# A change to a kernel

A Trainium2 kernel in raw Bass. Each change is traced through the code before it is run; then its result is given, and at the end why.

## The inputs

From the reference program:

~~~python
D_MODEL = 2048
BATCH = 1
SEQ = 256
DEPTH = 2
N_MIXERS = 2
N_RET_LAYERS = (DEPTH + 1) // 2
N_POOL_LAYERS = DEPTH // 2
EPS = 1e-6
N_RET_HEADS = 8
RET_QK_DIM = D_MODEL
RET_V_DIM = 2 * D_MODEL
RET_HEAD_QK = RET_QK_DIM // N_RET_HEADS
RET_HEAD_V = RET_V_DIM // N_RET_HEADS
RET_GATE_DIM = RET_V_DIM
RET_IN_COLS = 2 * RET_QK_DIM + RET_V_DIM + RET_GATE_DIM
RET_CHUNK = 128
ROPE_BASE = 10000.0
POOL_WIDTH = 2 * D_MODEL
POOL_WINDOWS = (2, 4, 8, 16)
POOL_GROUPS = len(POOL_WINDOWS)
POOL_GROUP_DIM = POOL_WIDTH // POOL_GROUPS
DEPTH_2 = 1
CHUNK = 64
PLE_DIM = 256
DN_HEADS = 16
DN_HEAD_DIM = 128
DN_WIDTH = DN_HEADS * DN_HEAD_DIM
SHORT_CONV = 4
CONV_CH = D_MODEL
CONV_KERNEL = 31
N_BRANCHES = 2
IN_SIZES = (3 * DN_WIDTH,
            DN_WIDTH,
            DN_HEADS,
            DN_HEADS,
            2 * CONV_CH,
            CONV_CH,
            N_BRANCHES * D_MODEL)
IN_COLS = sum(IN_SIZES)
_drawn_inputs = setup_inputs
def setup_inputs(seed=0):
    out = dict(first_inputs(seed))
    for name, value in second_inputs(seed + 1).items():
        if name != "x":
            out[name + "_2"] = value
    return out
def setup_inputs(seed=0):
    import zlib
    import numpy as np
    out = dict(_drawn_inputs(seed))
    spreads = {}
    factors = {'pool_b_grp': 8.0, 'b_gate_2': 8.0, 'b_dw_2': 3.751, 'ln_g_2': 2.978, 'ln_b_2': 8.0}
    for name, (base, spread) in spreads.items():
        noise = np.random.default_rng([zlib.crc32(name.encode()), seed]).standard_normal(out[name].shape)
        drawn = base * np.exp(spread * noise) if base else spread * noise
        out[name] = __import__('jax').numpy.asarray(drawn.astype(out[name].dtype))
    for name, factor in factors.items():
        out[name] = (out[name] * factor).astype(out[name].dtype)
    return out
~~~

## The kernel

This version passes the check below. Parts that the changes do not touch are left out, as marked.

~~~python
from collections import namedtuple
from contextlib import ExitStack
import concourse.bass as bass
import numpy as np
from concourse import mybir
F32 = mybir.dt.float32
F32R = mybir.dt.float32r
ALU = mybir.AluOpType
ACT = mybir.ActivationFunctionType
AX = mybir.AxisListType
P = 128
SEQ = 256
NT = SEQ // P
DM = 2048
# ... lines 15 to 18 left out
RING = 4
K16 = DM // (KPC * P)
K32 = 2 * K16
RET_HEADS = 8
# ... lines 23 to 31 left out
LONG = 31
BLK = 32
ROWS = BLK // 4
LV = 34
TRI, REC = 5, 5
M1, TU, M2, UP, FIN = range(1, TRI + 1)
VN0, ST, R1, VN1, O1 = range(1, REC + 1)
SUMS = ("11", "T1", "T3", "T2", "22", "21", "T4")
SUM_BANK = {"11": 4, "T1": 5, "T3": 7, "T2": 6, "22": 2, "21": 0, "T4": 1}
PLACES = ("11", "12", "21", "22")
PLACE_AFTER = {"11": "12", "12": "22", "22": "21", "21": "11"}
JOIN = 6
def pool_out():
    plain = lambda b, ks: [(b, k) for k in ks]
    out = plain(0, range(2, 12)) + plain(1, range(2, 10))
    mixed = iter(plain(0, range(12, 16)) + plain(1, (10, 11)))
    for n, w in enumerate(SUMS):
        out += [(0, w)] + ([next(mixed)] if n != 1 else [])
    out += plain(1, (12,)) + [(1, "blank")] + plain(1, range(13, 16))
    turn = len(out)
    out += plain(2, range(4, 9))
    mixed = iter(plain(2, range(9, 16)) + plain(3, range(4, 9)))
    for g, bare in ((1, (3, 4)), (2, ())):
        for n, w in enumerate(SUMS):
            out += [(g, w)] + ([next(mixed)] if n not in bare else [])
    out += plain(3, (9,)) + [(3, "blank")] + plain(3, range(10, 13)) + [(3, "blank")] + plain(3, range(13, 16))
    return out, turn
# ... lines 59 to 75 stand in the diff
RO_PLAN, RO_TURN = ret_out()
RO_QUADS = ((0, 0), (1, 0))
RO_LAST = [max(x for x, (g, w) in enumerate(RO_PLAN) if w == "T4" and RO_QUADS[g][0] == pair) for pair in range(2)]
Stage = namedtuple("Stage", "plan quads last turn at first mixes pairs tiles")
def blanks(stage, x):
    n = x + 1
    while n < len(stage.plan) and stage.plan[n][1] == "blank":
        n += 1
    return n - x - 1
def pool_place(g, w):
    at = w
    for _ in range(g):
        at = PLACE_AFTER[at]
    return PLACES.index(at)
R_PER, R_N = 3 * K16, RET_HEADS
RO_PER, RO_N = 2 * K32, 2
P_PER, P_N = 4 * K16 + 2 * (GDIM // (KPC * P)), GROUPS
D_PER, D_N = 4 * K16, 4
G_PER, G_N = 5 * K16, 4
Y_PER, Y_N = 2 * K16, 4
O_PER, O_N = 2 * K16, 2
E_PER = RING
E_REAL = 2
BLANK = E_PER - E_REAL
R_AT = 0
RO_AT = R_AT + R_PER * R_N
P_AT = RO_AT + len(RO_PLAN)
PO_AT = P_AT + P_PER * P_N
# ... lines 104 to 123 left out
RO = Stage(RO_PLAN, RO_QUADS, RO_LAST, RO_TURN, RO_AT, 0, 0, 0, (12,))
PO = Stage(PO_PLAN, PO_QUADS, PO_LAST, PO_TURN, PO_AT, 2, 1, 2, (0, 4))
# ... lines 126 to 148 left out
def build(nc, dram):
    with ExitStack() as outer:
# ... lines 151 to 180 left out
        with ExitStack() as s:
# ... lines 182 to 213 left out
            with ExitStack() as r:
                row = sb(r, "row", [P, DM])
# ... lines 216 to 311 left out
        cum_rows = nc.dram_tensor("cum_rows", [NT, DN_HEADS, P], F32).ap()
        e_rows = nc.dram_tensor("e_rows", [P, E_REAL, NT, NB], F32).ap()
        diag_in = nc.dram_tensor("diag_in", [P // BLK, NT * HG, BLK, BLK], F32).ap()
        diag_out = nc.dram_tensor("diag_out", [P // BLK, NT * HG, BLK, BLK], F32).ap()
        block = outer.enter_context(nc.Block())
        con_in, cols_in, rot_in, mask_in = (sem(n) for n in "con_in cols_in rot_in mask_in".split())
        x_in = [sem(f"x_in{n}") for n in range(5)]
        raw_in = [sem(f"raw_in{n}") for n in range(RING)]
        hi_done = sem("hi_done")
        lo_done = sem("lo_done")
        multiplied = sem("multiplied")
        t_ps, t_hi, t_lo = sem("t_ps"), sem("t_hi"), sem("t_lo")
        row_sq = [sem(f"row_sq{n}") for n in range(6)]
        row_sum, row_ms, row_rstd, rows_sb = sem("row_sum"), sem("row_ms"), sem("row_rstd"), sem("rows_sb")
        rot_scaled, fn_t = sem("rot_scaled"), sem("fn_t")
        const_set, warm = sem("const_set"), sem("warm")
        h_out = sem("h_out")
        stored = sem("stored")
        rope_t, rope_done, qkT_ps, qkT_sb, sT_ps, sT_sb, v_sb, o_ps = (
            sem(n) for n in "rope_t rope_done qkT_ps qkT_sb sT_ps sT_sb v_sb o_ps".split())
        bst_done, rrs_done, on_sb, z_sb, oz_sb = (
            sem(n) for n in "bst_done rrs_done on_sb z_sb oz_sb".split())
        pu_lo, pu_sb, pool_step, rrow_in, pz_sb, mix_hi, mix_lo, pb_in, mz_add, mz_sb, pb_used = (
            sem(n) for n in ("pu_lo pu_sb pool_step rrow_in pz_sb mix_hi mix_lo pb_in mz_add mz_sb "
                             "pb_used").split())
        row_in = sem("row_in")
# ... lines 338 to 343 stand in the diff
        p1_sb, p1_sb_0 = rope_done, 2 * R_N
        joined, joined_0 = bst_done, 2 * NT * R_N
        ba_in, small_hi, small_lo, ba_ps, beta_sb, ad_sb, ea_sb, sp_a, gl_sb, cum_sb = (
            sem(n) for n in ("ba_in small_hi small_lo ba_ps beta_sb ad_sb ea_sb sp_a gl_sb "
                             "cum_sb").split())
        piece_ps, high_sb, sum_sb, conv0_sb, conv_tap, kqv_sb, dt_sub, dt_sb, sq_sb, sqn_sb, en_sb, gk_sb = (
            sem(n) for n in "piece_ps high_sb sum_sb conv0_sb conv_tap kqv_sb dt_sub dt_sb sq_sb sqn_sb en_sb gk_sb".split())
        scratch_out, dt_in, xn_in, u_in = (sem(n) for n in "scratch_out dt_in xn_in u_in".split())
        ee_sb, e_out = (sem(n) for n in "ee_sb e_out".split())
        inv_t, inv_done, esq_sb = (sem(n) for n in "inv_t inv_done esq_sb".split())
        k_ps, a_ps, a_sb, t0_sb, tri_ps, m1_sb, tu_sb, iu_sb, fin_sb = (
            sem(n) for n in ("k_ps a_ps a_sb t0_sb tri_ps m1_sb tu_sb iu_sb "
                             "fin_sb").split())
        q_ps, qk_ps, qk_sb, v_turned, vb_sb, ke_sb, rec_ps, rec_sb, vb1_sb, o1_sb = (
            sem(n) for n in "q_ps qk_ps qk_sb v_turned vb_sb ke_sb rec_ps rec_sb vb1_sb o1_sb".split())
        o1s_sb, osq_sb, omean_sb, ors_sb, zd_sb, od_sb = (
            sem(n) for n in "o1s_sb osq_sb omean_sb ors_sb zd_sb od_sb".split())
        bg_in, bg1_in, sgb_sb, g_read, wl_set, zb_sb, gate_add, ga_sb, fn_t2 = (
            sem(n) for n in "bg_in bg1_in sgb_sb g_read wl_set zb_sb gate_add ga_sb fn_t2".split())
        long_tap = [sem(f"long_tap{c}") for c in range(QT)]
        zt_sb = sem("zt_sb")
        ut_ps, up_sb, scaled_sb, scaled_add, part_sb = (
            sem(n) for n in "ut_ps up_sb scaled_sb scaled_add part_sb".split())
        def by_act(k):
            return k % 5 in (2, 4)
# ... lines 369 to 385 left out
                             "ep_sb out_sb").split())
        def half(bank, c):
            return PS[:, bank + c // 2, (c % 2) * SEQ:(c % 2 + 1) * SEQ]
        def wide(b):
            return PS[:, 4 - 4 * b:8 - 4 * b]
        def held(y):
            return 2 if y == 0 else y
        def pieces(y):
            return (slice(2, 4), slice(0, 1), slice(1, 2)) if y == 2 else (slice(0, 2), slice(2, 3), slice(3, 4))
        def steps_before(i, b):
            return sum(2 * (g + 5) for g in range(i)) + b * (i + 5)
        def heads(bank):
            return PS[:, bank:bank + 2].rearrange("p t (h n) -> p t h n", h=HG)
        def even_blocks(v):
            return v.rearrange("p t (b two m) -> p (t b) two m", two=2, m=BLK)[:, :, 0]
        def flat(v):
            return v[:].rearrange("p t h n -> p t (h n)")
        def scalar_of(v, i, t, h):
            return v[:, t, bass.ds(i * HG + h, 1)]
        def mixing():
            return [junk[:, v].rearrange("p t n -> p (t n)").rearrange("p (a n) -> p a n", n=SEQ)
                    for v in range(2)]
        def loaded(eng, g, w):
            m = pool_place(g, w)
            loads = sum(pool_place(n, v) == m for n in range(g + 1) for v in PLACES)
            eng.wait_ge(quad_in[m], quad_in_0[m] + 16 * loads)
# ... lines 412 to 418 stand in the diff
        def _(sp):
            x = dram["x"].rearrange("(t p) n -> p t n", p=P)
            def chunk(q, s):
                sp.wait_ge(lo_done, q * RING + (s + 1))
                sp.dma_start(raw[:, s].rearrange("p k n -> p (k n)"), dram["stream"][q * RING + s]).then_inc(raw_in[s], 16)
            def piece(u):
                sp.dma_start(xT[:, 4 * u:4 * u + 4], dram["xT"][:, 4 * u:4 * u + 4]).then_inc(x_in[u], 16)
            def masks(lo, hi):
                sp.dma_start(dmask[:, lo:hi], dram["dmask"][:, lo:hi]).then_inc(mask_in, 16)
            piece(0)
            sp.dma_start(cols[:], dram["cols"]).then_inc(cols_in, 16)
            for u in range(RING):
                chunk(0, u)
            piece(1)
            for j in range(RING, 6 * RING):
                chunk(j // RING, j % RING)
                if j in (5, 7):
                    piece((j - 1) // 2)
                if 8 <= j < 12:
                    u = j - 8
                    sp.dma_start(H[:, :, u * NB:(u + 1) * NB], x[:, :, u * NB:(u + 1) * NB]).then_inc(x_in[4], 16)
                if j == 12:
                    sp.dma_start(rot[:], dram["rot"]).then_inc(rot_in, 16)
                if j == 13:
                    sp.dma_start(con[:], dram["con"]).then_inc(con_in, 16)
                if j in (14, 16, 18, 20):
                    masks(j - 14, j - 12)
            with sp.Fori(6, RO_AT // RING) as i:
                for s in range(RING):
                    chunk(i, s)
            def quad_load(stage, g, w):
                m = pool_place(stage.first + g, w)
                row = dram["stream"][stage.at + stage.plan.index((g, SUMS[PLACES.index(w)]))]
                sp.dma_start(quad[:, m].rearrange("p k n -> p (k n)"), row).then_inc(quad_in[m], 16)
            def out_chunks(stage, start, tiles_done):
                q = stage.at // RING
                for x, (g, w) in enumerate(stage.plan):
                    if w in SUMS or w == "blank":
                        sp.wait_ge(lo_done, q * RING + (x + 1))
# ... lines 458 to 460 left out
                    if x == start:
                        sp.wait_ge(t_lo, tiles_done)
                        for v in PLACES:
                            quad_load(stage, 0, v)
                    if x >= RING:
                        g, w = stage.plan[x - RING]
                        if w in ("T3", "22", "21", "T4") and g + 1 < len(stage.quads):
                            sp.wait_ge(lo_done, q * RING + (x + 1))
                            quad_load(stage, g + 1, {"T3": "11", "22": "12", "21": "22", "T4": "21"}[w])
            out_chunks(RO, 12, (T_R + R_N) * QT)
# ... lines 471 to 473 left out
            out_chunks(PO, 17, (T_P + 8) * QT)
            def projection(q):
                for s in range(E_REAL):
                    chunk(q, s)
                for s in range(E_REAL, E_PER):
                    sp.wait_ge(lo_done, q * RING + (s + 1))
# ... lines 480 to 489 left out
            def delta_dma(i, first):
                q = i * (D_PER // RING) + (D_AT // RING + 2)
                for j in range(D_PER):
# ... lines 493 to 500 left out
                    if j == 12:
                        sp.wait_ge(sqn_sb, i * 2 + 1)
                        sp.dma_start(xi[:], dram["eye"]).then_inc(xn_in, 16)
# ... lines 504 to 528 left out
            with sp.Fori(G_AT // RING + 2, E_AT // RING) as i:
                for s in range(RING):
                    chunk(i, s)
            projection(E_AT // RING)
            with sp.Fori(PG_AT // RING, CHUNKS // RING) as i:
                for s in range(RING):
                    chunk(i, s)
            out = dram["out"].rearrange("(t p) n -> p t n", p=P)
            for t in range(NT):
                for u in range(4):
                    sp.wait_ge(out_sb, 4 * t + u + 1)
                    sp.dma_start(out[:, t, u * NB:(u + 1) * NB], eb[:, t, u * NB:(u + 1) * NB]).then_inc(stored, 16)
            sp.wait_ge(stored, 4 * NT * 16)
        @block.gpsimd
        def _(pool):
            nc.gpsimd.memset(mhalf[:], -0.5).then_inc(const_set, 1)
            nc.gpsimd.memset(epsilon[:], EPS).then_inc(const_set, 1)
            pool.wait_ge(const_set, 2)
            def row_scale(use, t=slice(0, NT)):
                pool.wait_ge(row_sum, use + 1)
                nc.gpsimd.tensor_scalar(ms[:, use, t], ssq[:, use, t], 1.0 / DM, EPS, ALU.mult, ALU.add).then_inc(row_ms, 1)
                pool.wait_ge(row_ms, use + 1)
                nc.gpsimd.tensor_tensor(rstd[:, use, t], ms[:, use, t], mhalf[:, t], ALU.pow).then_inc(row_rstd, 1)
            row_scale(M_N1)
            with pool.Fori(0, R_N) as i:
                pool.wait_ge(bst_done, i * (2 * NT) + 2 * NT)
                nc.gpsimd.tensor_tensor(rvar[:], mv[:, :, 1], epsilon[:, 0:NT], ALU.add).then_inc(rrs_done, 1)
# ... lines 556 to 561 stand in the diff
            nc.gpsimd.memset(pU[:, :, :, 0:PAD], 0.0).then_inc(const_set, 1)
            def pads():
                nc.gpsimd.memset(pS[:, :, :, 0:PAD], 0.0).then_inc(const_set, 1)
            pads()
            pool.wait_ge(rrow_in, 16)
            pool.dma_start(rrow[:], rstd_rows.rearrange("t p -> (t p)").unsqueeze(0).to_broadcast([P, SEQ])).then_inc(rrow_in, 16)
            def bias(i):
                pool.wait_ge(mix_hi, i * 2 + 2)
                pool.dma_start(pB[:], dram["pool_b"][i].to_broadcast([P, GDIM])).then_inc(pb_in, 16)
            bias(0)
            for i in range(1, P_N):
                pool.wait_ge(pb_used, i)
                pool.wait_ge(mz_sb, i * 2)
                pads()
                bias(i)
            pool.wait_ge(t_ps, (T_P + 8) * 2)
            pool.dma_start(row[:], dram["final_norm"].to_broadcast([P, DM])).then_inc(row_in, 16)
            pool.dma_start(pE[:], dram["pT"]).then_inc(row_in, 16)
            row_scale(M_FN)
            pool.wait_ge(row_ms, M_N3 + 1)
            nc.gpsimd.tensor_tensor(both[:], ms[:, M_N3], mhalf[:, 0:NT], ALU.pow).then_inc(row_rstd, 1)
            pool.dma_start(wbr[:], dram["w_ba"]).then_inc(ba_in, 16)
            pool.dma_start(dtb[:], dram["dt_bias"].to_broadcast([P, DN_HEADS])).then_inc(ba_in, 16)
            pool.dma_start(alog[:], dram["a_log"].to_broadcast([P, DN_HEADS])).then_inc(ba_in, 16)
            pool.dma_start(wcv[:], dram["w_conv"]).then_inc(ba_in, 16)
            pool.dma_start(fold[:], dram["fold"]).then_inc(ba_in, 16)
# ... lines 588 to 627 left out
            pool.dma_start(wdw[:], dram["w_long"]).then_inc(bg_in, 16)
            nc.gpsimd.memset(up[:, :, 0:LONG - 1], 0.0).then_inc(const_set, 1)
            pool.dma_start(bg[:], dram["b_gate"][0].to_broadcast([P, NB])).then_inc(bg_in, 16)
            out_scale(D_N - 1)
            for n in (1, 2, 3, 4, 6, 7):
                pool.wait_ge(gate_add, n - (n == 6))
                pool.dma_start(bg[:], dram["b_gate"][n].to_broadcast([P, NB])).then_inc(bg_in, 16)
                if n == G_N:
                    pool.wait_ge(e_out, 16)
                    pool.wait_ge(zt_sb, G_N)
                    pool.dma_start(bg1[:], dram["b_gate"][n + 1].to_broadcast([P, NB])).then_inc(bg1_in, 16)
            pool.wait_ge(t_ps, (T_Y + Y_N) * 2)
            pool.dma_start(pT[:], dram["pT"]).then_inc(tail_in, 16)
            for u in range(E_REAL):
                pool.dma_start(eb[:, :, u * NB:(u + 1) * NB], e_rows[:, u]).then_inc(tail_in, 16)
            pool.dma_start(rpost[:], dram["g_post"].to_broadcast([P, DM])).then_inc(tail_in, 16)
            pool.dma_start(rple[:], dram["g_ple"].to_broadcast([P, DM])).then_inc(tail_in, 16)
# ... lines 645 to 647 left out
        def _(act):
# ... lines 649 to 656 left out
            def t_split_hi(use, dst, kt, scale, bank=6, turned=None):
                for c in range(QT):
                    act.wait_ge(t_ps, use * 2 + (c // 2 + 1))
                    piece = half(bank, c) if turned is None else turned[:, c]
                    to = dst[:, bass.ds(kt + c, 1), :].rearrange("p a n -> p (a n)")
                    if scale is None:
                        nc.scalar.copy(to, piece).then_inc(t_hi, 1)
                    else:
                        nc.scalar.activation(to, piece, ACT.Copy,
                                             scale=cols[:, bass.ds(scale(c), 1)]).then_inc(t_hi, 1)
            def squares(use, b, src, to):
                for t in range(NT):
                    if b:
                        act.wait_ge(row_sq[use], NT * (b - 1) + t + 1)
                    nc.scalar.activation(to[:, t], src[:, t], ACT.Square,
# ... lines 672 to 674 left out
            def by_token(to, bank, func, use, sem_to):
                for t in range(NT):
                    ins = nc.scalar.activation(to[:, t], PS[:, bank + t], func, scale=rstd[:, use, t:t + 1])
                ins.then_inc(sem_to, 1)
# ... lines 679 to 699 left out
                        norm1(NORM1_AT[j])
                    if first and j == 10:
                        act.wait_ge(x_in[4], 64)
                    if first and 10 <= j < 12:
                        for b in (2 * j - 20, 2 * j - 19):
                            squares(M_N1, b, quarter(H, b), XS[:, :, b * NB:(b + 1) * NB])
                    if not first and j == 5:
                        head_tail(i - 1)
                    if first and j == 18:
                        act.wait_ge(qkT_ps, 1)
                        nc.scalar.copy(qkT[:].rearrange("p a h n -> p (a h n)"),
                                       PS[:, 6:8].rearrange("p b n -> p (b n)")).then_inc(qkT_sb, 1)
                    if j == (19 if first else 15):
                        done(act, q, j)
                        act.wait_ge(row_rstd, M_N1 + 1)
                        by_token(vH, 2, ACT.Copy, M_N1, v_sb)
                    if j == (21 if first else 16):
                        act.wait_ge(sT_sb, i * 3 + 1)
                        nc.scalar.copy(sTH[:], sT).then_inc(v_sb, 1)
                done(act, q, R_PER - 1)
                by_token(zR, 4, ACT.Silu, M_N1, z_sb)
            head(0, True)
            for i in range(1, R_N):
                head(i, False)
            def quad_hi(stage, q, x):
# ... lines 725 to 730 stand in the diff
                nc.scalar.copy(whi[:, x % RING], quad_at(stage.first + g, w)).then_inc(hi_done, 1 + blanks(stage, x))
            def mixed_hi(stage, n):
                tile = stage.tiles[n]
                act.wait_ge(mix_sb, mix_sb_0 + (stage.mixes + n) * 5 + 5)
                nc.scalar.copy(aH[:, tile:tile + 4], mixing()[1]).then_inc(mix_sb_hi, 1)
            def first_product(stage, x):
                done(act, stage.at // RING, x)
                if stage.pairs or x == stage.last[1]:
                    act.wait_ge(joined, joined_0 + (stage.pairs + stage.last.index(x)) * JOIN)
                nc.scalar.copy(eE[:, 1, 0], PS[:, 4]).then_inc(p1_sb, 1)
            q = RO_AT // RING
            for x in range(len(RO_PLAN)):
                y = x + RING
                if y < len(RO_PLAN) and RO_PLAN[y][1] in SUMS:
                    quad_hi(RO, q, y)
                elif y >= len(RO_PLAN) or RO_PLAN[y][1] != "blank":
                    split_hi(q, y, blanks(RO, y))
                if x == 5:
                    head_tail(R_N - 1)
                if x == RO_MIX_HI_AT:
                    mixed_hi(RO, 0)
                if x in RO_LAST:
                    first_product(RO, x)
                for b, n in enumerate((RO_LAST[0] + 3, RO_TURN, RO_LAST[1] + 3)):
                    if x == n:
                        act.wait_ge(h_out, 2 + b + 1)
                        squares(M_N2, b, quarter(H, b), junk[:, 0])
# ... lines 758 to 762 left out
            def group(i, first):
                q = i * (P_PER // RING) + P_AT // RING
                for j in range(P_PER):
# ... lines 766 to 777 left out
                    if j + 1 in SPLIT_AT:
                        b = SPLIT_AT.index(j + 1)
# ... lines 780 to 785 left out
                        if first and b == 0:
                            act.wait_ge(row_rstd, M_N2 + 1)
                        by_token(pZ[:, :, b * NB:(b + 1) * NB], 4 + 2 * b, ACT.Silu, M_N2, pz_sb)
            def group_tail(i, w):
                t_split_hi(i * 2 + (T_P + w), oH, i * 8 + 4 * w, lambda c: i * 8 + (C_PS + 4 * w + c),
                           turned=mz_turned[:, w])
            group(0, True)
            for i in range(1, P_N):
                group(i, False)
            def norm_squares(b):
                act.wait_ge(h_out, 2 + 4 + b + 1)
                squares(M_FN, b, quarter(H, b), junk[:, 0])
            def scaled_squares(b):
                act.wait_ge(fn_t2, b + 1)
                squares(M_N3, b, quarter(H if b < 3 else XS, b), junk[:, 1])
            q = PO_AT // RING
            for x in range(len(PO_PLAN)):
                y = x + RING
                if y >= len(PO_PLAN):
                    projection_hi(EA_AT // RING - 1, y - len(PO_PLAN))
                elif PO_PLAN[y][1] in SUMS:
                    quad_hi(PO, q, y)
                elif PO_PLAN[y][1] != "blank":
                    split_hi(q, y, blanks(PO, y))
                if x in (4, 9):
                    group_tail(P_N - 1, x // 5)
                if x in MIX_HI_AT:
                    mixed_hi(PO, MIX_HI_AT.index(x))
                if x == 20:
                    act.wait_ge(row_in, 32)
                    nc.scalar.copy(pEh[:], pE[:]).then_inc(small_hi, 1)
                if x in PO_LAST:
                    first_product(PO, x)
                for n, b in ((PO_LAST[0] + 4, 0), (PO_TURN + 1, 1), (PO_LAST[1] + 4, 2)):
                    if x == n:
                        norm_squares(b)
                    if x == n + 2:
                        scaled_squares(b)
            norm_squares(3)
            scaled_squares(3)
            def norm3(u):
                t_split_hi(T_N3 + u, aH, 4 * u, lambda c: C_PRE + 4 * u + c, 6 - 2 * (u % 2))
            def projected(q, u, to, sem_to):
                done(act, q, u)
                nc.scalar.copy(to, PS[:, 2 * u:2 * u + 2]).then_inc(sem_to, 1)
            qe = EA_AT // RING
            split_hi(qe, RING)
            projected(qe, 0, eE[:, 0], ee_sb)
            norm3(0)
            split_hi(qe, RING + 1)
            projected(qe, 1, eE[:, 1], ee_sb)
            split_hi(qe, RING + 2)
            norm3(1)
            split_hi(qe, RING + 3)
            def decays():
                act.wait_ge(ad_sb, 1)
                nc.scalar.activation(beta[:], PS[:, 5, 0:64].rearrange("p (t n) -> p t n", t=NT)[:, :, 0:DN_HEADS],
                                     ACT.Sigmoid).then_inc(beta_sb, 1)
                nc.scalar.activation(sp1[:], ad[:], ACT.Abs).then_inc(sp_a, 1)
# ... lines 845 to 1004 left out
            def gate_b(b):
                act.wait_ge(gate_add, b + (G_N + 1))
                to = (sg, sg1)[b % 2]
                nc.scalar.activation(to[:], to[:], ACT.Sigmoid).then_inc(gb_sb, 1)
# ... lines 1009 to 1098 left out
        def _(dve):
            def split_lo(q, j, blank=0):
                s = j % RING
                dve.wait_ge(hi_done, q * RING + (j + 1))
                nc.vector.tensor_tensor(wlo[:, s], raw[:, s], whi[:, s].bitcast(F32),
                                        ALU.subtract).then_inc(lo_done, 1 + blank)
# ... lines 1105 to 1107 left out
            def turn(src, to, steps):
                for n in steps:
                    i, q = divmod(n, 4)
                    taken = src[i * BLK:(i + 1) * BLK].rearrange("p t (c q r) -> p t c q r", q=4, r=BLK)[:, :, :, q]
                    put = to[q * BLK:(q + 1) * BLK].rearrange("p c (t i m) -> p t c i m", t=NT, i=4)[:, :, :, i]
                    ins = nc.vector.transpose(put, taken)
                return ins
            def turn_back(src, to, steps):
                for n in steps:
                    a, i = divmod(n, 4)
                    taken = src[a * BLK:(a + 1) * BLK].rearrange("p h (t i m) -> p h t i m", t=NT, i=4)[:, :, :, i]
                    put = to[i * BLK:(i + 1) * BLK].rearrange("p t h (a r) -> p h t a r", a=4)[:, :, :, a]
                    ins = nc.vector.transpose(put, taken)
                return ins
            def t_split_lo(use, hi, lo, kt, scale, bank=6, turned=None, tiles=range(QT)):
                for c in tiles:
                    dve.wait_ge(t_hi, use * QT + (c // 2 * 2 + 2))
                    piece = half(bank, c) if turned is None else turned[:, c]
                    h = hi[:, bass.ds(kt + c, 1), :].rearrange("p a n -> p (a n)").bitcast(F32)
                    to = lo[:, bass.ds(kt + c, 1), :].rearrange("p a n -> p (a n)")
                    if scale is None:
                        nc.vector.tensor_tensor(to, piece, h, ALU.subtract).then_inc(t_lo, 1)
                    else:
                        nc.vector.scalar_tensor_tensor(out=to, in0=piece, scalar=cols[:, bass.ds(scale(c), 1)],
# ... lines 1132 to 1137 left out
            dve.sem_inc(lo_done, RING)
# ... lines 1139 to 1151 left out
            nc.vector.tensor_tensor(wlo[:, 0, 1], raw[:, 0, 1], whi[:, 0, 1].bitcast(F32), ALU.subtract).then_inc(lo_done, 1)
# ... lines 1153 to 1165 left out
            def rope(i):
# ... lines 1167 to 1169 left out
                for n, (ha, fa, hb, fb, op) in enumerate(steps):
                    if n:
                        dve.wait_ge(rope_done, i * 2 + 1)
                    nc.vector.tensor_tensor(rt[:, 0], x[:, :, :, ha], fa, ALU.mult).then_inc(rope_t, 1)
                    nc.vector.tensor_tensor(rt[:, 1], x[:, :, :, hb], fb, ALU.mult).then_inc(rope_t, 1)
                    dve.wait_ge(rope_t, i * 4 + 2 * (n + 1))
# ... lines 1176 to 1227 left out
                                                                 scalar=rstd[:, M_N1, t:t + 1],
                                                                 in1=vH[:, t].bitcast(F32), op0=ALU.mult,
                                                                 op1=ALU.subtract)
                        ins.then_inc(sT_sb, 1)
                    if j == (21 if first else 16):
                        dve.wait_ge(v_sb, i * 2 + 2)
                        nc.vector.tensor_tensor(sTL[:], sT, sTH[:].bitcast(F32), ALU.subtract).then_inc(sT_sb, 1)
                    if j == (23 if first else 19):
                        group_stats(i)
                    if not first and j == 20:
                        group_norm(i)
                if first:
                    group_norm(i)
                dve.wait_ge(z_sb, i + 1)
                dve.wait_ge(on_sb, i * NT + NT)
                nc.vector.tensor_tensor(oR[:], oR[:], zR[:], ALU.mult).then_inc(oz_sb, 1)
            head(0, True)
            for i in range(1, R_N):
                head(i, False)
            def quad_sum(g, to, v, w):
                loaded(dve, g, v)
                nc.vector.tensor_tensor(quad_at(g, to), quad_at(g, to), quad_at(g, v), ALU.add).then_inc(quad_add, 1)
            def quad_lo(stage, q, x):
                s, (g, w) = x % RING, stage.plan[x]
                g += stage.first
# ... lines 1253 to 1258 stand in the diff
                    dve.wait_ge(quad_add, added(g, "T1"))
                    quad_sum(g, "12", "22", "T3")
                    quad_sum(g, "11", "22", "T2")
                if w == "T2":
                    quad_sum(g, "11", "21", "T4")
            def mixed_lo(stage, n, step):
                whole, part = mixing()
                tile = stage.tiles[n]
                early, late = slice(0, P), slice(P, SEQ)
                at = mix_sb_0 + (stage.mixes + n) * 5
                if step == 0:
                    if n == 0:
                        done(dve, stage.at // RING, 0)
                    nc.vector.tensor_tensor(whole, oH[:, 4 * n:4 * n + 4].bitcast(F32), oL[:, 4 * n:4 * n + 4].bitcast(F32),
                                            ALU.add).then_inc(mix_sb, 1)
                if step == 1:
                    dve.wait_ge(mix_sb, at + 1)
                    def tiles(v):
                        return v.rearrange("p (k n) -> p k n", k=KPC)
                    a11, a12, a21, a22 = whole[:, 0:2, early], whole[:, 2:4, early], whole[:, 0:2, late], whole[:, 2:4, late]
                    nc.vector.tensor_tensor(tiles(part[:, 0]), a22, a21, ALU.subtract).then_inc(mix_sb, 1)
                    nc.vector.tensor_tensor(tiles(part[:, 2]), a11, a21, ALU.subtract).then_inc(mix_sb, 1)
                    dve.wait_ge(mix_sb, at + 2)
                    nc.vector.scalar_tensor_tensor(out=tiles(part[:, 1]), in0=tiles(part[:, 0]), scalar=-1.0, in1=a11,
                                                   op0=ALU.mult, op1=ALU.subtract).then_inc(mix_sb, 1)
# ... lines 1284 to 1314 left out
            q = RO_AT // RING
            for x in range(len(RO_PLAN)):
                y = x + RING
                if y < len(RO_PLAN) and RO_PLAN[y][1] in SUMS:
                    quad_lo(RO, q, y)
                elif y >= len(RO_PLAN) or RO_PLAN[y][1] != "blank":
                    split_lo(q, y, blanks(RO, y))
                if x <= 5:
                    turn_head(R_N - 1, x)
                if x in RO_MIX_AT:
                    mixed_lo(RO, 0, RO_MIX_AT.index(x))
                if x == RO_LAST[0]:
                    dve.wait_ge(x_in[4], 64)
                for pair, last in enumerate(RO_LAST):
                    if last <= x < last + 5:
                        join_products(RO, pair, x - last)
# ... lines 1331 to 1344 left out
            done(dve, q, len(RO_PLAN) - 1)
# ... lines 1346 to 1384 left out
                    nc.vector.tensor_tensor(own_size, u[:, :, 0:early], sizes, ALU.mult).then_inc(pool_step, 1)
                    nc.vector.scalar_tensor_tensor(out=u[:, :, early:], in0=u[:, :, early:], scalar=float(-POOL_WINDOWS[i]),
                                                   in1=v[:, :, PAD + early:], op0=ALU.mult, op1=ALU.add).then_inc(pool_step, 1)
                    dve.wait_ge(pool_step, at + 1)
                    nc.vector.tensor_tensor(u[:, :, 0:early], own_size, v[:, :, PAD:PAD + early], ALU.add).then_inc(pool_step, 1)
            def group(i, first):
                q = i * (P_PER // RING) + P_AT // RING
                for j in range(P_PER):
                    split_lo(q, j + RING)
                    if first and j == 1:
                        t_split_lo(T_N2 + 3, aH, aL, 12, lambda c: C_PN + 12 + c, 0)
                    if not first:
                        after_group(i - 1, j, 2)
                    for b in range(2):
                        if j == ADD_AT[b]:
                            dve.wait_ge(pu_lo, i * 2 + (b + 1))
                            u = pU[:, b, :, PAD:]
                            nc.vector.tensor_tensor(u, wide(b)[:, :, 0:SEQ], u, ALU.add).then_inc(pu_sb, 1)
                        if j in SUM_AT[b][:i + 3]:
                            window_sum(i, b, SUM_AT[b].index(j))
                        if j == SPLIT_AT[b]:
                            dve.wait_ge(mix_hi, i * 2 + (b + 1))
                            nc.vector.tensor_tensor(mL[:, b * QT:(b + 1) * QT], pU[:, b, :, PAD:],
                                                    mH[:, b * QT:(b + 1) * QT].bitcast(F32),
                                                    ALU.subtract).then_inc(mix_lo, 1)
                    if j in (35, 39):
                        w = (j - 35) // 4
                        done(dve, q, j)
                        if w == 0:
                            dve.wait_ge(pb_in, i * 16 + 16)
                        dve.wait_ge(mz_sb, i * 2 + w)
                        for t in range(NT):
                            ins = nc.vector.scalar_tensor_tensor(out=mz[:, t], in0=PS[:, 2 * w + t],
                                                                 scalar=cols[:, bass.ds(i * NT + (C_WIN + t), 1)],
                                                                 in1=pB[:, w * NB:(w + 1) * NB], op0=ALU.mult,
                                                                 op1=ALU.add)
                        ins.then_inc(mz_add, 1)
                        dve.wait_ge(pz_sb, i * 2 + (w + 1))
                        dve.wait_ge(mz_add, i * 2 + (w + 1))
                        gate = pZ[:, :, w * NB:(w + 1) * NB]
                        nc.vector.tensor_tensor(gate, mz[:], gate, ALU.mult).then_inc(mz_sb, 1)
                dve.sem_inc(pb_used, 1)
            group(0, True)
            for i in range(1, P_N):
                group(i, False)
            def by_final_norm(b):
                dve.wait_ge(row_in, 32)
                if b < 3:
                    dve.wait_ge(row_sq[M_FN], NT * (b + 1))
                else:
                    dve.wait_ge(h_out, 2 + 4 + 4)
                nc.vector.tensor_tensor(quarter(H if b < 3 else XS, b), quarter(H, b),
                                        row[:, b * NB:(b + 1) * NB][:, None, :].to_broadcast([P, NT, NB]),
                                        ALU.mult).then_inc(fn_t2, 1)
            q = PO_AT // RING
            for x in range(len(PO_PLAN)):
                y = x + RING
                if y >= len(PO_PLAN):
                    projection_lo(EA_AT // RING - 1, y - len(PO_PLAN))
                elif PO_PLAN[y][1] in SUMS:
                    quad_lo(PO, q, y)
                elif PO_PLAN[y][1] != "blank":
                    split_lo(q, y, blanks(PO, y))
                if x <= 9:
                    after_group(P_N - 1, x, 4)
                for n, at in enumerate(MIX_AT):
                    if x in at:
                        mixed_lo(PO, n, at.index(x))
                if x == 21:
                    dve.wait_ge(small_hi, 2)
                    nc.vector.tensor_tensor(pEl[:], pE[:], pEh[:].bitcast(F32), ALU.subtract).then_inc(small_lo, 1)
                for pair, last in enumerate(PO_LAST):
                    if last <= x < last + 5:
                        join_products(PO, pair, x - last)
                if x == PO_LAST[0] + 5:
                    by_final_norm(0)
                if x == PO_TURN - 1:
                    done(dve, q, x)
                    dve.wait_ge(joined, joined_0 + (PO.pairs + 1) * JOIN)
# ... lines 1464 to 1469 left out
            dve.wait_ge(joined, joined_0 + (PO.pairs + 2) * JOIN)
# ... lines 1471 to 1502 left out
            def add_bias(bank, to, n):
# ... lines 1504 to 1508 left out
                nc.vector.tensor_tensor(to[:], PS[:, bank:bank + 2],
# ... lines 1510 to 1705 left out
            def tap(i, k):
# ... lines 1707 to 1712 left out
                for c in range(QT):
# ... lines 1714 to 1718 left out
                    to = yl[:, c] if k < LONG - 1 else uT[:, i * QT + c]
                    nc.vector.scalar_tensor_tensor(out=to, in0=up[:, c, k:k + SEQ], scalar=w, in1=yl[:, c],
# ... lines 1721 to 1727 left out
            def group_sum(i):
                dve.wait_ge(long_tap[QT - 1], own_taps(i + 1, 0))
                to = mean if i else rln
                if i > 1:
                    dve.wait_ge(part_sb, 2 * i - 1)
                nc.vector.tensor_reduce(to[:], uT[:, i * QT:i * QT + QT].rearrange("p c n -> p n c"), AX.X,
# ... lines 1734 to 1977 left out
        def _(pe):
            mm = nc.tensor.matmul
            def chunk_a(q, j, kt, hi, lo, bank, last, first=False, blank=0):
# ... lines 1981 to 1983 left out
                else:
                    pe.wait_ge(lo_done, q * RING + (RING + j + 1))
                for k in range(KPC):
                    if first and k:
                        pe.wait_ge(lo_done, RING + 1)
# ... lines 1989 to 1994 left out
            def chunk_half(q, j, kt, hi, lo, bank, t, last):
                s = j % RING
                pe.wait_ge(lo_done, q * RING + (RING + j + 1))
# ... lines 1998 to 2003 left out
            def chunk_w(q, j, kt, b, last):
# ... lines 2005 to 2010 left out
                pe.wait_ge(lo_done, q * RING + (RING + j + 1))
# ... lines 2012 to 2016 left out
            def chunk_d(q, j, kt, order, ready):
                s = j % RING
                pe.wait_ge(lo_done, q * RING + (RING + j + 1))
# ... lines 2020 to 2087 left out
            for i in range(1, R_N):
                head(i, False)
            def out_products(stage):
                def banks_of(x):
                    g, w = stage.plan[x]
                    if w in SUMS:
# ... lines 2094 to 2100 left out
                pooled = stage is PO
                q = stage.at // RING
                for x, (g, w) in enumerate(stage.plan):
# ... lines 2104 to 2107 left out
                    for bank in banks:
                        if outer(x, bank)[0]:
# ... lines 2110 to 2112 left out
                            if bank >= 4 and not pair and not pooled:
                                pe.wait_ge(t_lo, (T_R + R_N) * QT)
# ... lines 2115 to 2120 left out
                    if not pooled and w == 14 and g == 0:
                        pe.wait_ge(t_lo, (T_R + R_N) * QT)
                    pe.wait_ge(lo_done, q * RING + (RING + x + 1))
                    if w in SUMS:
                        bank, n = banks[0], stage.quads[g][1]
                        begin, end = outer(x, bank)
                        if w in ("T1", "T2", "T3", "22"):
                            pe.wait_ge(mix_sb_lo, mix_sb_lo_0 + stage.mixes + n + 1)
                        for k in range(KPC):
                            if w in ("11", "21", "T4"):
                                tile = 4 * n + k + (0 if w == "11" else KPC)
                                tok = slice(P if w == "T4" else 0, SEQ if w == "T4" else P)
                                hi, lo = oH[:, tile, tok], oL[:, tile, tok]
                            else:
                                tile = stage.tiles[n] + ("T1", "T2", "T3", "22").index(w)
# ... lines 2136 to 2149 left out
            out_products(RO)
# ... lines 2151 to 2181 left out
            out_products(PO)
# ... lines 2183 to 2252 left out
            def delta(i, first):
                q = i * (D_PER // RING) + D_AT // RING
                for j in range(D_PER):
# ... lines 2256 to 2262 left out
                    if b < 3:
                        if b:
                            ready = [(sum_sb, i * 9 + (3 * b - 2 + n)) for n in range(3)]
                        elif first:
# ... lines 2267 to 2323 left out
            def gated(i, first):
                q = i * (G_PER // RING) + G_AT // RING
                for j in range(G_PER):
# ... lines 2327 to 2344 left out
                    elif b == 3:
# ... lines 2346 to 2363 left out
            for j in range(8 * K16):
                b, k, last = j // K16, (j % K16) * KPC, j % K16 == K16 - 1
                if k == 0:
                    if b < 2:
                        pe.wait_ge(g_read, G_N * 3 + (2 + b))
                    elif b == 2:
                        pe.wait_ge(zb_sb, G_N + 1)
                    elif b == 3:
# ... lines 2372 to 2415 left out
            for b in range(4):
# ... lines 2417 to 2419 left out
                elif b == 1:
# ... lines 2421 to 2467 left out
def stream(a):
# ... lines 2469 to 2478 left out
    def out_stream(w, plan, quads):
        parts = chunks(w, whole)
        rows = []
        for g, w in plan:
            if w == "blank" or w in SUMS[len(PLACES):]:
                rows += [np.zeros_like(parts[0][0:1])]
            elif w not in SUMS:
                rows += [parts[g][w:w + 1]]
            else:
                pair, n = quads[g]
                row, column = PLACES[SUMS.index(w)]
                k = 2 * n + int(row) - 1
                rows += [parts[2 * pair + int(column) - 1][k:k + 1]]
        return rows
    out += out_stream(a["ret_w_out"][0], RO_PLAN, RO_QUADS)
# ... lines 2494 to 2511 left out
def arrays_of(inputs):
# ... lines 2513 to 2516 left out
    arrays = {
        "x": a["x"][0],
        "xT": a["x"][0].T.reshape(16, P, SEQ).transpose(1, 0, 2),
        "stream": stream(a),
# ... lines 2521 to 2537 left out
def kernel(**inputs):
# ... lines 2539 to 2541 left out
    arrays, dram = {}, {}
    for name, a in arrays_of(inputs).items():
        arrays[f"in_{name}"] = a
        dram[name] = nc.dram_tensor(f"in_{name}", a.shape, mybir.dt.from_np(a.dtype), kind="ExternalInput").ap()
    dram["out"] = nc.dram_tensor("out_0", (SEQ, DM), F32, kind="ExternalOutput").ap()
    build(nc, dram)
    r = run_bass_kernel_spmd(nc, [arrays], core_ids=[0])
    return r.results[0]["out_0"].reshape(1, SEQ, DM)
~~~

## The check

Each version is built for the chip and then run in the instruction-level simulator with its race detector on. The run must end, and the outputs must be finite and agree with the reference within bounds. A version can fail by a data race, a semaphore race, a deadlock, NaN or inf, wrong values, a read of memory that it has not written, or a refusal by the build. The simulator fills memory that was never written with NaN and refuses most reads of bytes that still belong to an earlier tile.

## Change 1, to the kernel above

~~~diff
--- before.py
+++ after.py
@@ -59,17 +59,18 @@
 PO_PLAN, PO_TURN = pool_out()
 PO_QUADS = ((0, 0), (1, 0), (1, 1))
 PO_LAST = [max(x for x, (g, w) in enumerate(PO_PLAN) if w == "T4" and PO_QUADS[g][0] == pair) for pair in range(2)]
+ADDED_ORDER = ("11", "T3", "22", "T1", "21", "T2", "T4")
 def ret_out():
     plain = lambda b, ks: [(b, k) for k in ks]
     out = plain(0, range(2, 10)) + plain(1, range(2, 7))
     mixed = iter(plain(0, range(10, 16)) + plain(1, (7,)))
-    for w in SUMS:
+    for w in ADDED_ORDER:
         out += [(0, w), next(mixed)]
     out += plain(1, range(8, 16))
     turn = len(out)
     out += plain(2, range(2, 10))
     mixed = iter(plain(2, range(10, 16)) + plain(3, (2,)))
-    for w in SUMS:
+    for w in ADDED_ORDER:
         out += [(1, w), next(mixed)]
     out += plain(3, range(3, 10)) + [(3, "blank")] + plain(3, range(10, 15)) + [(3, "blank")] + plain(3, (15,))
     return out, turn
@@ -338,6 +339,7 @@
         quad_in = [v_sb, qkT_sb, sT_sb, rrs_done]
         quad_in_0 = [2 * R_N, R_N, 3 * R_N, 2 * R_N]
         quad_add, quad_add_0 = oz_sb, R_N
+        third_add, third_add_0 = rope_t, 4 * R_N
         mix_sb, mix_sb_0 = on_sb, R_N * NT
         mix_sb_hi, mix_sb_hi_0 = z_sb, R_N
         mix_sb_lo, mix_sb_lo_0 = o_ps, R_N
@@ -412,7 +414,10 @@
         def quad_at(g, w):
             return quad[:, pool_place(g, {"T1": "11", "T2": "11", "T4": "11", "T3": "12"}.get(w, w))]
         def added(g, w):
-            return quad_add_0 + 4 * g + ("T1", "T3", "T2", "T4").index(w) + 1
+            by_dma = 3 * 16
+            if g < PO.first:
+                return quad_add_0 + by_dma * g + 16 * (("T1", "T2", "T4").index(w) + 1)
+            return quad_add_0 + by_dma * PO.first + 4 * (g - PO.first) + ("T1", "T3", "T2", "T4").index(w) + 1
         def done(eng, q, j):
             eng.wait_ge(multiplied, q * RING + (RING + j + 1))
         @block.sync
@@ -556,6 +561,20 @@
                 pool.wait_ge(rrs_done, i * 2 + 1)
                 nc.gpsimd.tensor_tensor(rrs[:], rvar[:], mhalf[:, 0:NT], ALU.pow).then_inc(rrs_done, 1)
             pool.wait_ge(row_sq[M_N2], 8)
+            def add_block(g, to, v, sem_to):
+                row = dram["stream"][RO_AT + RO_PLAN.index((g, SUMS[PLACES.index(v)]))]
+                pool.dma_start(quad_at(g, to).rearrange("p k n -> p (k n)"), row, accum_op=ALU.add).then_inc(sem_to, 16)
+            def low_taken(g, w):
+                pool.wait_ge(lo_done, RO_AT + RING + RO_PLAN.index((g, w)) + 1)
+            for g in range(len(RO_QUADS)):
+                loaded(pool, g, "12")
+                add_block(g, "12", "22", third_add)
+                low_taken(g, "11")
+                add_block(g, "11", "12", quad_add)
+                low_taken(g, "T1")
+                add_block(g, "11", "22", quad_add)
+                low_taken(g, "T2")
+                add_block(g, "11", "21", quad_add)
             row_scale(M_N2)
             pool.wait_ge(row_rstd, M_N2 + 1)
             pool.dma_start(rstd_rows.rearrange("t p -> p t"), rstd[:, M_N2], allow_slow_non_contiguous=True).then_inc(rrow_in, 16)
@@ -725,6 +744,8 @@
                 g, w = stage.plan[x]
                 if w in PLACES:
                     loaded(act, stage.first + g, w)
+                elif stage is RO and w == "T3":
+                    act.wait_ge(third_add, third_add_0 + 16 * (g + 1))
                 else:
                     act.wait_ge(quad_add, added(stage.first + g, w))
                 act.wait_ge(multiplied, q * RING + (x + 1))
@@ -1253,6 +1274,8 @@
                 dve.wait_ge(hi_done, q * RING + (x + 1))
                 nc.vector.tensor_tensor(wlo[:, s], quad_at(g, w), whi[:, s].bitcast(F32),
                                         ALU.subtract).then_inc(lo_done, 1 + blanks(stage, x))
+                if stage is RO:
+                    return
                 if w == "11":
                     quad_sum(g, "11", "12", "T1")
                 if w == "T1":
~~~

### Trace

1. The hunks in order.
 - Module level: new tuple `ADDED_ORDER = ("11","T3","22","T1","21","T2","T4")`. `ret_out` runs over it twice in place of `SUMS`, which permutes seven RO_PLAN entries per group.
 - Semaphores: `third_add, third_add_0 = rope_t, 4 * R_N`.
 - `added(g, w)`: for g < PO.first, 48 per group and 16 per step over T1, T2, T4. For later groups, the old 4 per group, offset by 96.
 - Pool: four accumulating DMAs per RO group from `dram["stream"]` into `quad`, incrementing `rope_t` or `oz_sb` by 16, with `low_taken` waits on `lo_done`. They stand between `pool.wait_ge(row_sq[M_N2], 8)` and `row_scale(M_N2)`.
 - Act, `quad_hi`: T3 in RO waits `third_add`; other sums keep `quad_add`.
 - Vector, `quad_lo`: returns before its `quad_sum` calls when the stage is RO.

2. Plan positions. `plain(0, range(2,10))` gives 8 entries and `plain(1, range(2,7))` gives 5, so (0,"11") is at 13. Sums take every second entry: T3 15, "22" 17, T1 19, "21" 21, T2 23, T4 25. `mixed` has 6 + 1 = 7 entries, matching seven `next` calls. RO_LAST[0] = 25. The next 8 entries are `plain(1, range(8,16))`, at 27 to 34, so RO_TURN = 35. Group 1 starts at 35 + 8 = 43.

3. Does each add read the right DRAM row? `add_block` uses `SUMS[PLACES.index(v)]`. For "12" that is "T1", for "21" "T3", for "22" "T2". `out_stream` puts place `PLACES[SUMS.index(w)]` in the row of w, and `quad_load` uses the same mapping. The row belongs to the intended block, wherever the permutation moved it. This closes.

4. Are the arithmetic sums right? "12" += "22" gives T3. "11" += "12" gives T1, += "22" gives T2, += "21" gives T4. `quad_at` maps T1, T2, T4 to "11" and T3 to "12". The T1 add reads "12" from DRAM, so the earlier change of the SBUF copy does not spoil it.

5. Are the low-part waits right? `low_taken` waits `lo_done >= RO_AT + RING + index + 1`. The sync queue's own formula for entry x-RING is `q*RING + (x+1)`, equal to RO_AT + RING + (x-RING) + 1. They agree. The waits after "11", T1 and T2 each protect the accumulator block until the vector engine has read it.

6. Does a next-group load overwrite a block too early? After T3's low part, "11" of group 1 goes to place 1, which is group 0's "12". After "22" it loads place 3, after "21" place 2, after T4 place 0. The SBUF places "22" and "21" are no longer read by sums, so their low part is their last reader. T3's low part follows its high part, which waited for the DMA. No conflict is visible.

7. Is the accumulating DMA legal? The Trainium skill's DMA page says per-element accumulate is SWDGE only, meaning issued from GpSimd; these are `pool.dma_start`. The destination is SBUF, each element is named once, and the rearranged shape equals the one `quad_load` uses. The same page warns that an accumulate beside another access of the same bytes must wait for it. "12" is awaited by `loaded(pool, g, "12")`. For "11", `low_taken` implies act had passed `loaded(act, ..., "11")`. Successive adds into "11" are separated through act's `quad_add` wait, the low part and `low_taken`. This closes.

8. Counts. `oz_sb` reaches 8 from the heads. Group 0 adds make 24, 40, 56; group 1 makes 72, 88, 104. `added(0,"T1")` = 8 + 16 = 24, `added(1,"T1")` = 8 + 48 + 16 = 72. PO begins at 8 + 96 = 104 and its first target is 105. `rope_t` has waits `i*4 + 2*(n+1)`, whose last value is 7*4 + 4 = 32 = 4 * R_N, so T3 of group 0 waits for 48 and group 1 for 64. Arithmetic agrees with the increments.

9. When does pool reach the first add? In order its stream is: `row_scale(M_N1)`, the loop over R_N heads, `pool.wait_ge(row_sq[M_N2], 8)`, then `loaded(pool, 0, "12")` and the first `add_block`. The wait is context above the added lines, so it precedes them. Who supplies 8? `squares(use, b, ...)` waits `row_sq[use] >= NT*(b-1)+t+1` before piece b > 0. For b = 1 that is 1 and 2, so piece 0 contributes 2. The vector wait `row_sq[M_FN] >= NT*(b+1)` says the same: two per piece. Eight therefore needs all four pieces b = 0..3.

10. When do those squares run? In act's RO loop, `for b, n in enumerate((RO_LAST[0] + 3, RO_TURN, RO_LAST[1] + 3))` issues b = 0 at x = 28, b = 1 at x = 35 and b = 2 three entries after group 1's T4. Each also waits `h_out >= 3 + b`, supplied from joined products. Piece b = 3 is in the left-out lines, but pieces 0 to 2 alone put the value 8 behind x = 28 at the earliest.

11. Where does act first need pool's add? With `y = x + RING`, T3 at 15 is handled at x = 11. `quad_hi(RO, q, 15)` executes `act.wait_ge(third_add, 32 + 16)`. The heads bring `rope_t` to 32; the missing 16 comes only from pool's first add, which is behind the `row_sq[M_N2]` wait of step 9. Act stands at x = 11, so `squares(M_N2, 0, ...)` at x = 28 is never issued. The cycle is: act waits for pool's DMA, pool waits for act's squares.

12. Could another engine release it? The vector engine waits `hi_done` for entry 15, which act gives, so `lo_done` stops. TensorE waits for that `lo_done`, and sync's further chunks stop too. In the old code vector supplied the sums and pool had no part in RO, so the same wait was harmless. Even past T3, T1 at 19 would need pool's `quad_add` before x = 28.

13. Does anything fail before x = 11 of the RO loop? Entries below 15 are ordinary chunks plus "11", whose `loaded` waits are unchanged. No added DMA has been issued by then, so no new access or increment can race. PE's order over banks with the permuted sums is decided partly in left-out lines, but entries from 15 on are never multiplied.

14. The only fault found is the cyclic wait of step 11, certain on every schedule because both waits sit in fixed program order. Data, counts and legality of the adds otherwise hold. The forecast is a deadlock in the first out-projection, with act stuck on `third_add` and pool stuck on `row_sq[M_N2]`.

Verdict before the run: it deadlocks (chance of passing: 3 in 100).

### Result

The version deadlocked.

~~~text
DeadlockException: Deadlock detected!
simulate(): machine quiescent with 17 timeline(s) still parked — deadlock:
  core 0 I-1120: parked on SemWait { wait: SyncWait { sync_type: semaphore, id: 120, ant_name: Some("row_sq1"), wait_mode: sem_ge_imm, wait_value: Some(8), wait_reg: None }, receive_overhead_ns: 8 }
  core 0 I-13922: parked on SemWait { wait: SyncWait { sync_type: semaphore, id: 114, ant_name: Some("lo_done"), wait_mode: sem_ge_imm, wait_value: Some(212), wait_reg: None }, receive_overhead_ns: 12 }
  core 0 I-200: parked on SemWait { wait: SyncWait { sync_type: semaphore, id: 114, ant_name: Some("lo_done"), wait_mode: sem_ge_imm, wait_value: Some(212), wait_reg: None }, receive_overhead_ns: 0 }
  core 0 I-2555: parked on SemWait { wait: SyncWait { sync_type: semaphore, id: 135, ant_name: Some("rope_t"), wait_mode: sem_ge_imm, wait_value: Some(48), wait_reg: None }, receive_overhead_ns: 4 }
  core 0 I-6832: parked on SemWait { wait: SyncWait { sync_type: semaphore, id: 113, ant_name: Some("hi_done"), wait_mode: sem_ge_imm, wait_value: Some(208), wait_reg: None }, receive_overhead_ns: 7 }
[cut]
~~~

## Trying a fix

Step 11 found this cycle. `row_sq1` at 8 is pool's `row_sq[M_N2]` wait; `rope_t` at 48 is act's `third_add` wait for T3, 32 + 16. `hi_done` 208 and `lo_done` 212 follow from entry 15. The repair must issue the adds before waiting for all squares.

~~~diff
--- before.py
+++ after.py
@@ -561,5 +561,4 @@
                 pool.wait_ge(rrs_done, i * 2 + 1)
                 nc.gpsimd.tensor_tensor(rrs[:], rvar[:], mhalf[:, 0:NT], ALU.pow).then_inc(rrs_done, 1)
-            pool.wait_ge(row_sq[M_N2], 8)
             def add_block(g, to, v, sem_to):
                 row = dram["stream"][RO_AT + RO_PLAN.index((g, SUMS[PLACES.index(v)]))]
@@ -576,4 +575,5 @@
                 low_taken(g, "T2")
                 add_block(g, "11", "21", quad_add)
+            pool.wait_ge(row_sq[M_N2], 8)
             row_scale(M_N2)
             pool.wait_ge(row_rstd, M_N2 + 1)
~~~

Pool now reaches the first add after the heads, needing only the load of "12", which sync issues at entry 12. The remaining adds need low parts already ahead of them in the plan, and the norm still waits for 8. The counts 48, 64 and 24 to 104 agree. The new risk is what the deadlock hid: left-out TensorE bank order or joins under the permuted plan, and any left-out use of `rope_t` or `oz_sb`. These weigh less than the closed cycle. Chance of passing: 77 in 100.

The patched version stopped with an error in the simulator.

~~~text
RuntimeError: Attempt to update semaphore #135 rope_t in software dma but it must start at 0 and instead its value is 32
~~~

### A second try, on top of the first

The run shows that the first fault is gone and a hidden one now shows: pool reached its first add. `third_add` is `rope_t`, which `rope` had brought to 4 * 8 = 32, and a semaphore must be at 0 at its first software DMA. `quad_add` is `oz_sb`, at 8 after the heads, so the "T1" add has the same slip. The change's alias and `add_block(..., quad_add)` set it off. The adds need a semaphore that only pool's DMAs raise, from 0. `pb_in` is one; its printed wait must move by 8 * 16. A new semaphore would serve too, but how many remain free is not printed. With one semaphore, "T3" and "T1" could be in flight together, so pool must await "T3" before "T1"; here it awaits each add.

~~~diff
--- before.py
+++ after.py
@@ -340,5 +340,5 @@
         quad_in_0 = [2 * R_N, R_N, 3 * R_N, 2 * R_N]
         quad_add, quad_add_0 = oz_sb, R_N
-        third_add, third_add_0 = rope_t, 4 * R_N
+        block_add, block_adds = pb_in, 4 * len(RO_QUADS)
         mix_sb, mix_sb_0 = on_sb, R_N * NT
         mix_sb_hi, mix_sb_hi_0 = z_sb, R_N
@@ -415,8 +415,7 @@
             return quad[:, pool_place(g, {"T1": "11", "T2": "11", "T4": "11", "T3": "12"}.get(w, w))]
         def added(g, w):
-            by_dma = 3 * 16
             if g < PO.first:
-                return quad_add_0 + by_dma * g + 16 * (("T1", "T2", "T4").index(w) + 1)
-            return quad_add_0 + by_dma * PO.first + 4 * (g - PO.first) + ("T1", "T3", "T2", "T4").index(w) + 1
+                return 16 * (4 * g + ("T3", "T1", "T2", "T4").index(w) + 1)
+            return quad_add_0 + 4 * (g - PO.first) + ("T1", "T3", "T2", "T4").index(w) + 1
         def done(eng, q, j):
             eng.wait_ge(multiplied, q * RING + (RING + j + 1))
@@ -561,18 +560,19 @@
                 pool.wait_ge(rrs_done, i * 2 + 1)
                 nc.gpsimd.tensor_tensor(rrs[:], rvar[:], mhalf[:, 0:NT], ALU.pow).then_inc(rrs_done, 1)
-            def add_block(g, to, v, sem_to):
+            def add_block(g, w, v):
                 row = dram["stream"][RO_AT + RO_PLAN.index((g, SUMS[PLACES.index(v)]))]
-                pool.dma_start(quad_at(g, to).rearrange("p k n -> p (k n)"), row, accum_op=ALU.add).then_inc(sem_to, 16)
+                pool.dma_start(quad_at(g, w).rearrange("p k n -> p (k n)"), row, accum_op=ALU.add).then_inc(block_add, 16)
+                pool.wait_ge(block_add, added(g, w))
             def low_taken(g, w):
                 pool.wait_ge(lo_done, RO_AT + RING + RO_PLAN.index((g, w)) + 1)
             for g in range(len(RO_QUADS)):
                 loaded(pool, g, "12")
-                add_block(g, "12", "22", third_add)
+                add_block(g, "T3", "22")
                 low_taken(g, "11")
-                add_block(g, "11", "12", quad_add)
+                add_block(g, "T1", "12")
                 low_taken(g, "T1")
-                add_block(g, "11", "22", quad_add)
+                add_block(g, "T2", "22")
                 low_taken(g, "T2")
-                add_block(g, "11", "21", quad_add)
+                add_block(g, "T4", "21")
             pool.wait_ge(row_sq[M_N2], 8)
             row_scale(M_N2)
@@ -745,8 +745,6 @@
                 if w in PLACES:
                     loaded(act, stage.first + g, w)
-                elif stage is RO and w == "T3":
-                    act.wait_ge(third_add, third_add_0 + 16 * (g + 1))
                 else:
-                    act.wait_ge(quad_add, added(stage.first + g, w))
+                    act.wait_ge(block_add if stage is RO else quad_add, added(stage.first + g, w))
                 act.wait_ge(multiplied, q * RING + (x + 1))
                 nc.scalar.copy(whi[:, x % RING], quad_at(stage.first + g, w)).then_inc(hi_done, 1 + blanks(stage, x))
@@ -1435,5 +1433,5 @@
                         done(dve, q, j)
                         if w == 0:
-                            dve.wait_ge(pb_in, i * 16 + 16)
+                            dve.wait_ge(pb_in, (i + block_adds) * 16 + 16)
                         dve.wait_ge(mz_sb, i * 2 + w)
                         for t in range(NT):
~~~

The adds bring `pb_in` from 0 to 128 in steps of 16, and the bias loads follow at 144, which the vector wait now names. Each add waits for the one before it, so no later increment races act's wait. `oz_sb` stands at 8 before PO, whose first target is 9. Risks remain in left-out lines: another wait on `pb_in`, a count built on `oz_sb`, TensorE's banks under the permuted plan, or values hidden so far. Chance of passing: 72 in 100.

The patched version passed the check.

The run confirms the earlier wait position, the `pb_in` counts and the adds' values together; no hunk was tested alone, and no chip ran it. The patch cures both faults. It gives up an overlap: "T1" cannot be added while "T3" is in flight, which a second semaphore would allow. Pool's waits after "T1" and "T2" repeat order that `low_taken` gives. That pool's DMAs alone raise `pb_in` rested on left-out lines too.

## Why change 1 failed

The deciding rule comes from the code: an engine takes its queue in order, so two waits that each stand ahead of the other's supplier never end. Before the change the vector engine made the sums, so Pool's wait for all squares held up nothing in the first out-projection. A chip would hang too (not run).

The second fault has another rule. The Trainium skill's DMA page asks for a semaphore of its own for DMA, at 0 at its first DMA use, and the simulator enforces this for a software DMA. Pool's accumulating DMAs are software DMAs, while `rope_t` and `oz_sb` had already been raised by the vector engine in the heads. Before the change no printed line put a DMA increment on either: the sums raised `oz_sb` by one each from the vector engine.

The trace in hindsight. Steps 9 to 11 decided the first fault, and they hold. Steps 7 and 8 passed over the second: they checked the legality and the totals of the adds, but not the value at which each semaphore met its first software DMA. So step 7 closed the legality of the adds too early, and step 14 is false where it says that their legality otherwise holds. The `quad_in` semaphores also begin their DMA increments above 0, and that passes; their loads are issued from sync, and the error names a software DMA. The patched version ran the adds to the end with outputs within bounds, which bears out steps 3 to 6 on data and order. It says nothing for the totals of step 8, which it replaced. Step 10 left piece b = 3 to lines left out, without depending on them.

To carry over. When work another engine waits for is added to an in-order queue, check each wait already standing ahead of it: if that wait's supplier comes later in the waiting engine's own program, the queues deadlock. When that work is a software DMA, check also that its semaphore is at 0 at the first one.
